# A change to a kernel

A Trainium2 kernel in raw Bass. Each change is traced through the code before it is run; then its result is given, and at the end why.

## The inputs

From the reference program:

~~~python
D_MODEL = 1024
BATCH = 1
SEQ = 256
DEPTH = 1
DEC_BATCH = 8
DEC_SEQ = 8
PAST_LEN = 2048
PAGE_SIZE = 128
MIX_WIDTH = D_MODEL
MOBA_HEADS = 8
MOBA_HEAD_DIM = 64
D_MOBA = MOBA_HEADS * MOBA_HEAD_DIM
MOBA_BLOCK = 256
MOBA_TOPK = 3
Q_BLOCK = 32
ROPE_THETA = 500000.0
ROPE_DIMS = MOBA_HEAD_DIM // 4
GLA_HEADS = 4
GLA_DK = 64
GLA_DV = 128
D_GLA_K = GLA_HEADS * GLA_DK
D_GLA = GLA_HEADS * GLA_DV
GLA_GATE_RANK = 16
GLA_GATE_NORM = 16.0
GLA_CHUNK = 64
D_FF = 2816
N_SUBLAYERS = 3
ALPHA = (2.0 * DEPTH) ** 0.25
BETA = (8.0 * DEPTH) ** -0.25
LN_EPS = 1e-5
RMS_EPS = 1e-6
MIX_COLS = (D_MOBA, D_MOBA, D_MOBA, D_GLA_K, D_GLA_K, D_GLA, D_GLA, GLA_GATE_RANK)
MIX_SPLITS = tuple(int(s) for s in np.cumsum(MIX_COLS)[:-1])
D_MIX_IN = int(sum(MIX_COLS))
kernel_name = 'hybrid_moba_gla_macaron_step'
_drawn_inputs = setup_inputs
def setup_inputs(seed: int = 0) -> dict:
    key = jax.random.key(seed)
    ks = jax.random.split(key, 21)
    n_pages = PAST_LEN // PAGE_SIZE
    n_phys = (DEC_BATCH * n_pages * 5) // 4
    def nrm(k, shape, scale):
        return jax.random.normal(k, shape, jnp.float32) * scale
    page_table = jax.random.permutation(ks[5], n_phys)[:DEC_BATCH * n_pages]
    page_table = page_table.reshape(DEC_BATCH, n_pages).astype(jnp.int32)
    return {
        'x_prompt': nrm(ks[0], (BATCH, SEQ, D_MODEL), 1.0),
        'x_sample': nrm(ks[1], (DEC_BATCH, DEC_SEQ, D_MODEL), 1.0),
        'cache_k': nrm(ks[2], (DEPTH, n_phys, PAGE_SIZE, MOBA_HEADS, MOBA_HEAD_DIM), 1.0),
        'cache_v': nrm(ks[3], (DEPTH, n_phys, PAGE_SIZE, MOBA_HEADS, MOBA_HEAD_DIM), 1.0),
        'state_gla': nrm(ks[4], (DEPTH, DEC_BATCH, GLA_HEADS, GLA_DK, GLA_DV), 1.0),
        'page_table': page_table,
        'c_prompt': nrm(ks[6], (BATCH, D_MODEL), 1.0),
        'c_sample': nrm(ks[7], (DEC_BATCH, D_MODEL), 1.0),
        'w_ada': nrm(ks[8], (DEPTH, D_MODEL, 3 * N_SUBLAYERS * D_MODEL), 0.5 * D_MODEL ** -0.5),
        'b_ada': nrm(ks[9], (DEPTH, 3 * N_SUBLAYERS * D_MODEL), 0.01),
        'ln_g': 1.0 + nrm(ks[10], (DEPTH, N_SUBLAYERS, D_MODEL), 0.01),
        'ln_b': nrm(ks[11], (DEPTH, N_SUBLAYERS, D_MODEL), 0.01),
        'w_ffn1_in': nrm(ks[12], (DEPTH, D_MODEL, 2 * D_FF), D_MODEL ** -0.5),
        'w_ffn1_out': nrm(ks[13], (DEPTH, D_FF, D_MODEL), BETA * D_FF ** -0.5),
        'w_mix_in': nrm(ks[14], (DEPTH, D_MODEL, D_MIX_IN), D_MODEL ** -0.5),
        'w_gk_up': nrm(ks[15], (DEPTH, GLA_GATE_RANK, D_GLA_K), GLA_GATE_RANK ** -0.5),
        'b_gk': nrm(ks[16], (DEPTH, D_GLA_K), 0.1),
        'gla_norm_g': 1.0 + nrm(ks[17], (DEPTH, GLA_DV), 0.01),
        'w_mix_out': nrm(ks[18], (DEPTH, MIX_WIDTH, D_MODEL), BETA * MIX_WIDTH ** -0.5),
        'w_ffn2_in': nrm(ks[19], (DEPTH, D_MODEL, 2 * D_FF), D_MODEL ** -0.5),
        'w_ffn2_out': nrm(ks[20], (DEPTH, D_FF, D_MODEL), BETA * D_FF ** -0.5),
    }
def setup_inputs(seed=0):
    import zlib
    import numpy as np
    out = dict(_drawn_inputs(seed))
    spreads = {}
    factors = {'ln_g': 3.106, 'gla_norm_g': 200.0, 'cache_v': 15.89, 'ln_b': 5.512, 'cache_k': 4.979}
    for name, (base, spread) in spreads.items():
        noise = np.random.default_rng([zlib.crc32(name.encode()), seed]).standard_normal(out[name].shape)
        drawn = base * np.exp(spread * noise) if base else spread * noise
        out[name] = __import__('jax').numpy.asarray(drawn.astype(out[name].dtype))
    for name, factor in factors.items():
        out[name] = (out[name] * factor).astype(out[name].dtype)
    return out
~~~

## The kernel

This version passes the check below. Parts that the changes do not touch are left out, as marked.

~~~python
from contextlib import ExitStack
import numpy as np
import concourse.bass as bass
from concourse import mybir
F32 = mybir.dt.float32
F32R = mybir.dt.float32r
I32 = mybir.dt.int32
ALU = mybir.AluOpType
ACT = mybir.ActivationFunctionType
X_AXIS = mybir.AxisListType.X
P = 128
D = 1024
KT = D // P
S = 256
NB, T = 8, 8
NS = NB * T
# ... lines 17 to 21 left out
HP = H // 2
GH, GK, GV = 4, 64, 128
GP = GH // 2
# ... lines 25 to 32 left out
NM = 9
NC = 1 + NB
# ... lines 35 to 53 left out
    if MO <= n < MO + 2:
        return 32
    return 32 * sum(1 for m in range(n % R, n + 1, R) if not MO <= m < MO + 2)
def is_ada(n):
# ... lines 58 to 63 stand in the diff
def wbuf(n):
    return WPOS[n] % 2
def before_refill(n):
    return WSLOTS[WPOS[n] - 2] + 1 if WPOS[n] >= 2 else 0
# ... lines 68 to 143 left out
    queue, last, buf, before = [(MI + x) % R for x in range(R)] + [IN_H], {}, [], []
# ... lines 145 to 175 left out
def v_index(i, bi, g):
    return 8 * i + 4 * bi + g
def shape_constants():
# ... lines 179 to 185 stand in the diff
    rot = np.zeros((P, P))
    for m in range(P):
        d = m % HD
# ... lines 189 to 192 left out
    parts["rot"] = rot
    half = 8
    inv = np.float32(500000.0) ** (-np.arange(half, dtype=np.float32) / np.float32(half))
    pos = np.concatenate([np.arange(S), np.tile(PAST + np.arange(T), NB)]).astype(np.float32)
    ang = (pos[None, :] * inv.astype(np.float32)[:, None]).astype(np.float32)
    cos, sin = np.ones((P, N)), np.zeros((P, N))
    for m in range(P):
        if m % HD < 16:
            cos[m], sin[m] = np.cos(ang[m % 8]), np.sin(ang[m % 8])
    parts["cos"], parts["sin"] = cos, sin
    q = p[:, None]
    c1 = np.where(np.arange(P)[None] <= q, 0.0, NEG)
    c2 = np.where(np.arange(S)[None] <= q + P, 0.0, NEG)
    parts["causal"] = np.concatenate([c1, c2], 1)
    c_, bi_, hh_, t_ = p // 32, p // 16 % 2, p // 8 % 2, p % 8
    own = np.full((P, NPAIR, NS), NEG)
# ... lines 209 to 212 left out
    parts["own"] = own.reshape(P, -1)
    f = np.arange(4 * HD)[None]
    parts["diag"] = ((f // P == bi_[:, None]) & (f // HD % 2 == hh_[:, None])).astype(float)
    f = np.arange(HP * 2 * T)[None]
    parts["sel"] = ((f // 16 == c_[:, None]) & (f // 8 % 2 == bi_[:, None]) & (f % 8 == t_[:, None])).astype(float)
    tie = (np.arange(NBLK)[None, :] < np.arange(NBLK)[:, None]).astype(float)
    parts["tie"] = np.broadcast_to(tie.reshape(1, -1), (P, NBLK * NBLK))
    reset = np.ones((P, N))
    reset[:, [0] + [S + T * b for b in range(NB)]] = 0.0
    parts["reset"] = reset
# ... lines 223 to 226 left out
    parts["gmask"] = np.stack(masks, 1).reshape(P, -1).astype(float)
    parts["bmask"] = (np.arange(NB)[None] == q // T).astype(float)
    at, out = {}, []
    w = 0
    for name, a in parts.items():
        at[name] = (w, w + a.shape[1])
# ... lines 233 to 235 left out
CAT, CTAB = shape_constants()
# ... lines 237 to 243 left out
NPRM = _r
def layer_kernel(nc, a, o):
    ctx = ExitStack()
    with ctx:
        def sb(name, shape, dt=F32, where=ctx):
            return where.enter_context(nc.sbuf_tensor(name, shape, dt))
        def sem(name):
            return ctx.enter_context(nc.semaphore(name))
        cst = sb("cst", [P, CTAB.shape[1]])
        def C(name, rows=P):
            lo, hi = CAT[name]
            return cst[0:rows, lo:hi]
# ... lines 256 to 262 left out
        PT = sb("PT", [P, NPAGE, P])
        X = sb("X", [P, KT, N])
        Z = sb("Z", [P, KT, N])
# ... lines 266 to 270 left out
        mod = sb("mod", [P, NM * KT, NC])
        cpk = sb("cpk", [P, KT, 32])
        arow = sb("arow", [P, 2, 256])
        affine = sb("affine", [P, KT, NC])
        prmT = sb("prmT", [P, NPRM])
# ... lines 276 to 302 left out
        B = [ctx.enter_context(nc.psum_tensor(f"B{i}", [P, 512], F32)) for i in range(8)]
# ... lines 304 to 322 left out
        def page_at(b, j):
            if b == IN_H:
                half = (pages_h, pages_l)[j // 2][:, HP:KT, :].rearrange("p c n -> p (c n)")
# ... lines 326 to 358 left out
        prob_own, PT_own, om = arow[:, 0, 0:P], arow[:, 0, P:2 * P], arow[:, 1, :]
# ... lines 360 to 365 left out
        own_mask = C("own").rearrange("p (i s) -> p i s", i=NPAIR)
        tie_mask = C("tie").rearrange("p (n m) -> p n m", n=NBLK)
        gmask = C("gmask").rearrange("p (l i) -> p l i", l=5)
        landed = [sem(f"landed_{i}") for i in range(R)]
        landed_mo = [sem(f"landed_mo_{i}") for i in range(2)]
        page_landed = [sem(f"page_landed_{i}") for i in range(GROUPS + 3)]
        hi_ready, lo_ready = sem("hi_ready"), sem("lo_ready")
        used = sem("used")
        s_c, s_prm, s_x, s_cst = sem("c_landed"), sem("prm_landed"), sem("x_landed"), sem("cst_landed")
        s_early = sem("early_cst_landed")
        s_gla, s_pg = sem("gla_landed"), sem("pages_landed")
        act_step, dve_step, pool_step = sem("act_step"), sem("dve_step"), sem("pool_step")
# ... lines 378 to 384 stand in the diff
        mean_ready, d_ready, sq_ready, sq_used = sem("mean_ready"), sem("d_ready"), sem("sq_ready"), sem("sq_used")
        std_ready = sem("std_ready")
        rg_hi, rg_lo, mi_sig = sem("rg_hi"), sem("rg_lo"), sem("mi_sig")
        roped, mod_ready = sem("roped"), sem("mod_ready")
        new_ready = sem("new_ready")
        ps_max, ps_exp, ps_norm, po_hi = sem("ps_max"), sem("ps_exp"), sem("ps_norm"), sem("po_hi")
        g_abs, g_ln, g_D, g_e, g_qk = sem("g_abs"), sem("g_ln"), sem("g_D"), sem("g_e"), sem("g_qk")
        g_eb, kd_diff, g_kd, kd_ready, att_ready = (sem("g_eb"), sem("kd_diff"), sem("g_kd"), sem("kd_ready"),
                                                    sem("att_ready"))
        go_sq, go_r, go_o, go_hi, go_done = sem("go_sq"), sem("go_r"), sem("go_o"), sem("go_hi"), sem("go_done")
        x_scaled, x_final, rows_zero = sem("x_scaled"), sem("x_final"), sem("rows_zero")
        sp_half, km_ready = sem("sp_half"), sem("km_ready")
        q_zero, q_ready, pad_zero = sem("q_zero"), sem("q_ready"), sem("pad_zero")
        tp_filled, tp_act, tp_dve = sem("tp_filled"), sem("tp_act"), sem("tp_dve")
        s_out, own_ready, bias_ready, exp_done = sem("s_out"), sem("own_ready"), sem("bias_ready"), sem("exp_done")
        rinv_ready, v_used, pv_out, om_ready = sem("rinv_ready"), sem("v_used"), sem("pv_out"), sem("om_ready")
        late_copied, mo_whole = sem("late_copied"), sem("mo_whole")
        o_hi, s_act, s_dve = sem("o_hi"), sem("s_act"), sem("s_dve")
        y_T, y_act, y_dve, y_stored, stored = sem("y_T"), sem("y_act"), sem("y_dve"), sem("y_stored"), sem("stored")
        MEAN, VAR = B[7][:, 0:N], B[3][:, 0:N]
        Y_BANKS = [B[4], B[5], B[6], B[0], B[1], B[2]]
        Y_GROUPS = [(half, t) for half in range(2) for t in range(3)]
# ... lines 407 to 425 left out
        def _(sp):
# ... lines 427 to 449 left out
            def load_wide(t, src, c):
# ... lines 451 to 453 left out
                for ks in (slice(0, 4), slice(4, 8)):
                    sp.dma_start(dst[:, ks, :], src[:, ks, bass.ds(c, 256)]).then_inc(landing(t.n0), 16)
            def load_ada(n):
                turn, half = divmod(ADA_AT[n], 2)
                pair = PAIR_AT[turn]
# ... lines 459 to 464 left out
            def load_ffn_in(t, src, c):
# ... lines 466 to 468 left out
                for h in range(2):
                    sp.dma_start(dst[:, h, :, :], src[:, :, h, bass.ds(c, P)]).then_inc(landed[t.n0 % R], 16)
# ... lines 471 to 553 left out
        def _(pe):
            ident = C("ident")
# ... lines 556 to 598 left out
            def early_slot(k):
                t = At(MO + k)
                vh, vl = split_view(wh, t.n0, "wide"), split_view(wl, t.n0, "wide")
                parts = [(c, 0, N) for c in range(HP, KT)] + [(c, 0, S) for c in range(HP)]
                wait_high(t)
                for h in range(2):
                    for c, lo, hi in parts:
                        out, w = B[MO_BANKS[k] + h][:, lo:hi], vh[:, c, h * P:(h + 1) * P]
                        pe.matmul(out, w, Hh[:, c, lo:hi], start=(c == HP), stop=False)
                        pe.matmul(out, w, Hl[:, c, lo:hi], start=False, stop=False)
                wait_low(t)
                for h in range(2):
                    for c, lo, hi in parts:
                        pe.matmul(B[MO_BANKS[k] + h][:, lo:hi], vl[:, c, h * P:(h + 1) * P], Hh[:, c, lo:hi],
# ... lines 613 to 622 left out
            def turn_late(k):
                pe.wait_ge(late_copied, k + 1)
                for h in range(2):
                    m = pe.matmul(B[MO_BANKS[k] + h][:, S:N], arow[0:NS, k, h * P:(h + 1) * P], ident[0:NS, 0:NS],
                                  start=False, stop=True)
                m.then_inc(mo_whole, 1)
            def hidden_slot(t, half, bank):
                vh, vl = split_view(wh, t.n0, "ffn_out"), split_view(wl, t.n0, "ffn_out")
                wait_high(t)
                ks = range(11 * half, 11 * half + 11)
                product(B[bank][:, 0:N], t, [vh[:, k, :] for k in range(11)], [vl[:, k, :] for k in range(11)],
                        [Gh[:, k, :] for k in ks], [Gl[:, k, :] for k in ks],
                        half == 0, half == 1, False).then_inc(used, 1)
# ... lines 636 to 654 stand in the diff
                    for j in range(4):
                        if j % 2 == 0:
                            pe.wait_ge(out_read, i * 2 + (read + j // 2 - 1))
                        hidden_slot(At(base + j, i, 4), j % 2, j // 2)
            def keep_busy(bank, n):
                for _ in range(n):
                    pe.matmul(bank[:, :], ident, cst[:, 0:512], start=True, stop=True)
            def norm_mean(s):
# ... lines 663 to 665 left out
                pe.matmul(MEAN, C("mean"), zsum[:, :], start=True, stop=False)
                pe.wait_ge(z_ready, KT * s + KT - 1)
                pe.matmul(MEAN, C("mean"), Z[:, KT - 2, :], start=False, stop=False)
                pe.wait_ge(z_ready, KT * s + KT)
                pe.matmul(MEAN, C("mean"), Z[:, KT - 1, :], start=False, stop=True).then_inc(mean_ready, 1)
            def norm_var(s):
                for j in range(4):
                    pe.wait_ge(sq_ready, 4 * s + j + 1)
                    for k in range(2):
                        m = pe.matmul(VAR, C("mean"), sq[:, j % 2, k, :], start=(j == 0 and k == 0),
                                      stop=(j == 3 and k == 1))
                    m.then_inc(sq_used, 1)
            def x_tile(k):
# ... lines 679 to 682 left out
                for t, (t0, tn) in enumerate(TILES):
                    m = pe.transpose(B[(2 + k) % 4][:, t0:t0 + tn], xn[0:tn, t, k * P:(k + 1) * P],
                                     ident[0:tn, 0:tn])
# ... lines 686 to 688 left out
            for k in range(KT):
                m = pe.transpose(B[0][:, NC * k:NC * (k + 1)], crow[:, k * P:(k + 1) * P], ident[0:NC, 0:NC])
            m.then_inc(c_T, 1)
            pe.wait_ge(c_ready, 1)
            for k in range(8):
                ada_slot(A1 + k)
                if k == 4:
                    pe.wait_ge(s_prm, 16 * len(PRM_ROWS))
                    pe.transpose(B[1][:, 0:NPRM], prow[:, :], ident[0:NPRM, 0:NPRM]).then_inc(prm_T, 1)
                    pe.wait_ge(s_x, 32)
                if k >= 4:
# ... lines 700 to 710 stand in the diff
                    pe.wait_ge(out_read, i * 2 + (READ["F1"] + j - 1))
                    if i == 0 and j == 0:
                        first_slot(At(F1), "ffn_in", 0, 0)
                    else:
# ... lines 715 to 722 stand in the diff
                ada_slot(A2 + k)
                if k == 1:
                    norm_mean(0)
# ... lines 726 to 733 stand in the diff
                n, m = FILL_AT[key], BEFORE[FILL_AT[key]]
                if m is not None:
                    if on_act(FILLS[m]):
# ... lines 737 to 748 left out
            def turn_keys(i, j, bi):
                at = wait_pages(("k", i, j, bi))
                for p in range(4):
                    bank = turn_bank(("k", i, j, bi, p))
                    for c in range(HP):
                        m = pe.transpose(bank[:, c * P:(c + 1) * P], at[p][:, c * P:(c + 1) * P], ident)
# ... lines 755 to 765 left out
            def own_scores(i):
                bank = turn_bank(("own", i))
                for bi in range(2):
                    for c in range(HP):
                        m = pe.matmul(bank[32 * c:32 * c + 32, 0:NS], Qz[:, 2 * i + bi, c, :], knew[:, c, :],
                                      start=(bi == 0), stop=(bi == 1))
                m.then_inc(tp_filled, 1)
            def turn_probs(i):
                for q in range(5):
                    bank = turn_bank(("p", i, q))
                    pe.wait_ge(exp_done, 9 * i + min(2 * q + 2, 9))
                    if q < 4:
                        for p in range(4):
                            at = (4 * q + p) * P
                            m = pe.transpose(bank[:, p * P:(p + 1) * P], prob[:, at:at + P], ident)
                    else:
                        m = pe.transpose(bank[:, 0:P], prob_own, ident)
                    m.then_inc(tp_filled, 1)
            def values(i, bi, g):
                out = B[OB][:, bi * P:(bi + 1) * P]
                at = wait_pages(("v", i, g, bi))
# ... lines 787 to 804 left out
            def pick_heads(i):
                bank = turn_bank(("pick", i))
# ... lines 807 to 811 left out
            def prompt_scores(h):
                bank = turn_bank(("ps", h))
# ... lines 814 to 816 left out
                pe.matmul(bank[:, P:3 * P], q[:, P:S], k_[:, 0:S], start=True, stop=True).then_inc(tp_filled, 1)
            def turn_prompt(h):
                bank = turn_bank(("pt", h))
# ... lines 820 to 823 left out
            def prompt_values(c):
                bank = turn_bank(("po", c))
# ... lines 826 to 833 left out
            def level(lv):
# ... lines 835 to 837 left out
                for t in tiles:
                    t0 = TILES[t][0]
                    i0 = t0 if lv < 5 else P
                    for h in range(GH):
                        rows = slice(GK * (h % 2), GK * (h % 2) + GK)
                        at = 256 * t + h // 2 * P
# ... lines 844 to 874 left out
            def group_mean(h):
                bank = turn_bank(("gm", h))
                pe.wait_ge(go_sq, h + 1)
                pe.matmul(bank[:, 0:N], C("gmean"), gsq[h], start=True, stop=True).then_inc(tp_filled, 1)
            def turn_kd():
                bank = turn_bank(("kd", 0))
                pe.wait_ge(kd_ready, 1)
                for t in range(2):
                    for c in range(GP):
                        m = pe.transpose(bank[:, 256 * t + c * P:256 * t + (c + 1) * P],
                                         tK[:, c, t * P:(t + 1) * P], ident)
                m.then_inc(tp_filled, 1)
                bank = turn_bank(("kd", 1))
                for c in range(GP):
                    m = pe.transpose(bank[0:NS, c * P:(c + 1) * P], tK[:, c, S:N], ident)
                m.then_inc(tp_filled, 1)
            def state_prompt():
                bank = turn_bank(("sp",))
                wait_act(("kd", 0))
                for c in range(GP):
                    cs = slice(c * 256, (c + 1) * 256)
                    for t in range(2):
                        m = pe.matmul(bank[:, cs], kdn[:, t, c * P:(c + 1) * P], vgn[:, t, cs], start=(t == 0),
                                      stop=(t == 1))
                m.then_inc(tp_filled, 1)
            def state_sample(b):
                bank = turn_bank(("ss", b))
                pe.wait_ge(km_ready, b + 1)
                for c in range(GP):
                    cs = slice(c * 256, (c + 1) * 256)
                    m = pe.matmul(bank[:, cs], kdm[:, b % 2, c * P:(c + 1) * P], vgn[0:NS, 2, cs],
                                  start=True, stop=True)
                m.then_inc(tp_filled, 1)
            def mix(k):
# ... lines 909 to 926 left out
                if k == 15:
                    state_prompt()
                if 16 <= k <= 19:
# ... lines 930 to 935 stand in the diff
                for k in range(KT):
                    pe.matmul(rg[0:RANK, 0:N], wrgh[:, k, :], Hh[:, k, :], start=(k == 0), stop=False)
                    pe.matmul(rg[0:RANK, 0:N], wrgh[:, k, :], Hl[:, k, :], start=False, stop=False)
                    m = pe.matmul(rg[0:RANK, 0:N], wrgl[:, k, :], Hh[:, k, :], start=False, stop=(k == KT - 1))
# ... lines 940 to 946 stand in the diff
            def rotate(c):
                pe.wait_ge(out_read, READ["MI"] + c // 2 + 1)
                pe.matmul(turn_bank(("rot", c))[:, 0:N], C("rot"), M[:, c, :], start=True, stop=True
                          ).then_inc(tp_filled, 1)
            def turn_back(name, base):
                for t, (t0, tn) in enumerate(TILES):
                    bank = turn_bank((name, t))
                    for x in range(4):
                        m = pe.transpose(bank[0:tn, x * P:(x + 1) * P], M[:, base + x, t0:t0 + tn], ident)
# ... lines 956 to 1080 left out
            keep_busy(B[2], 6)
            for n, (half, t) in enumerate(Y_GROUPS):
                t0, tn = TILES[t]
                for k in range(4 * half, 4 * half + 4):
                    if t == 0:
                        pe.wait_ge(x_final, k + 1)
                    m = pe.transpose(Y_BANKS[n][0:tn, (k % 4) * P:(k % 4 + 1) * P], X[:, k, t0:t0 + tn], ident)
                m.then_inc(y_T, 1)
        @block.scalar
        def _(act):
            step = Steps(act, act_step)
            def act_(out, in_, func=ACT.Copy, **kw):
                return act.activation(out, in_, func, **kw)
# ... lines 1094 to 1099 left out
            def round_input(s, lo=0, hi=KT):
                src = scaled if s else Z
                act.wait_ge(hs_ready, s + 1 + (1 if s or lo else 0))
                act_(Hh[:, lo:hi, S:N], src[:, lo:hi, S:N]).then_inc(hh_ready, 1)
                for k in range(lo, hi):
                    act.wait_ge(h_ready, KT * s + k + 1)
                    if s:
                        act_(Hh[:, k, 0:S], src[:, k, 0:S], ACT.Identity, bias=mod[:, 3 * s * KT + k, 0:1]
                             ).then_inc(hh_ready, 1)
                    else:
                        act_(Hh[:, k, 0:S], src[:, k, 0:S]).then_inc(hh_ready, 1)
# ... lines 1111 to 1116 left out
            def norm_root(s):
                act.wait_ge(sq_used, 4 * s + 4)
                act_(rstd[:, :], VAR, ACT.Sqrt, bias=C("eps")).then_inc(std_ready, 1)
            act.dma_start(crow[0:1, :], a["c_prompt"]).then_inc(s_c, 16)
            act.dma_start(crow[1:NC, :], a["c_sample"]).then_inc(s_c, 16)
# ... lines 1122 to 1124 left out
            act.wait_ge(c_T, 1)
            act.wait_ge(c_zero, 1)
            act_(cpk[:, :, 0:NC], B[0][:, 0:NC * KT].rearrange("p (k c) -> p k c", k=KT)).then_inc(c_ready, 1)
            def ada_rows(pair, last):
# ... lines 1129 to 1135 stand in the diff
                if k == 4:
                    ada_rows(2, A1 + 5)
                act.wait_ge(x_T, k + 1)
                act_(X[:, k, :], B[(2 + k) % 4][:, 0:N]).then_inc(x_copied, 1)
# ... lines 1140 to 1219 left out
            def level_exps(lv):
                act.wait_ge(g_D, lv + 1)
                ns = N if lv == 0 else S
                act_(tE[:, :, 0:ns], (tD if lv == 0 else tE)[:, :, 0:ns], ACT.Exp, scale=1 / 16).then_inc(act_step, 1)
# ... lines 1224 to 1226 left out
                act_(tD[:, :, 0:ns], tD[:, :, 0:ns], ACT.Exp, scale=-1 / 16).then_inc(g_e, 1)
            def mix(k):
# ... lines 1229 to 1236 left out
                if k == 4:
                    act_(eb, bb[:, :, S:N], ACT.Exp, scale=1 / 16).then_inc(g_eb, 1)
                if k == 13:
                    act.wait_ge(kd_diff, 1)
                    act_(tE[:, :, :], tD[:, :, :], ACT.Exp, scale=-1 / 16).then_inc(g_kd, 1)
# ... lines 1242 to 1251 left out
                if k == 15:
                    wait_fill(("sp",))
                    src = tb(("sp",)).rearrange("p (c h v) -> p c h v", c=GP, h=2)
                    act_(stp[0:GK, :, :], src[0:GK, :, 0, :]).then_inc(sp_half, 1)
                    act_(stp[GK:P, :, :], src[GK:P, :, 1, :]).then_inc(tp_act, 1)
                if k == 16:
                    act.wait_ge(tp_dve, dve_through(FILL_AT[("gm", GH - 1)]))
                    step(act_(gv, gv, ACT.Ln))
                    act_(gv, gv, ACT.Exp, scale=-0.5).then_inc(go_r, 1)
# ... lines 1261 to 1270 left out
            for n in range(12):
# ... lines 1272 to 1284 left out
                if n == 1:
                    act.wait_ge(g_abs, 1)
                    step(act_(tK[:, :, :], tE[:, :, :], ACT.Exp, scale=-1.0))
                    act_(tQ[:, :, :], tK[:, :, :], ACT.Ln, bias=1.0).then_inc(g_ln, 1)
# ... lines 1289 to 1398 left out
            for k in range(KT):
                act.wait_ge(x_scaled, k + 1)
                b = PRM_AT["ln_b"] + 2 * KT + k
                act_(X[:, k, :], X[:, k, :], ACT.Identity, bias=prmT[:, b:b + 1]).then_inc(x_final, 1)
            for n in Y_ON_ACT:
                half, t = Y_GROUPS[n]
                tn = TILES[t][1]
                act.wait_ge(y_T, n + 1)
                act_(xn[0:tn, t, 512 * half:512 * (half + 1)], Y_BANKS[n][0:tn, :]).then_inc(y_act, 1)
        @block.vector
        def _(dve):
# ... lines 1410 to 1412 left out
            def low(t):
                n = t.n0
                dve.wait_ge(hi_ready, t(split_through))
                if before_refill(n):
                    dve.wait_ge(used, before_refill(n))
# ... lines 1418 to 1427 stand in the diff
            def gate_vec(m, w):
                v = mod[:, m * KT:(m + 1) * KT, :]
                step(dve.tensor_scalar(v, v, 1.0, w, ALU.add, ALU.mult))
            def samples(m):
                return mod[:, m * KT:(m + 1) * KT, 1:NC].unsqueeze(3).broadcast_to([P, KT, NB, T])
            def fuse_affine(s):
                sc, sh = mod[:, (3 * s + 1) * KT:(3 * s + 2) * KT, :], mod[:, 3 * s * KT:(3 * s + 1) * KT, :]
                lo = (s - 1) * KT
                g, b = [prmT[:, PRM_AT[name] + lo:PRM_AT[name] + lo + KT].unsqueeze(2).broadcast_to([P, KT, NC])
                        for name in ("ln_g", "ln_b")]
                step(dve.tensor_tensor(affine[:, :, :], sc, b, ALU.mult))
                step(dve.tensor_tensor(sh, sh, affine[:, :, :], ALU.add))
                step(dve.tensor_tensor(sc, sc, g, ALU.mult))
            def modulate(s, lo=0, hi=KT):
                dst = scaled if s else Z
                ds = dst[:, lo:hi, S:N].rearrange("p k (b t) -> p k b t", b=NB)
                src = (Z if s else X)[:, lo:hi, S:N]
                if s:
                    r = rstd[:, S:N].unsqueeze(1).broadcast_to([P, KT, NS])
                    step(dve.tensor_tensor(dst[:, :, S:N], src, r, ALU.mult))
                    src = dst[:, :, S:N]
                step(dve.tensor_tensor(ds, src.rearrange("p k (b t) -> p k b t", b=NB), samples(3 * s + 1)[:, lo:hi],
                                       ALU.mult))
                dve.tensor_tensor(ds, ds, samples(3 * s)[:, lo:hi], ALU.add).then_inc(hs_ready, 1)
                def prompt(k):
                    sc = mod[:, (3 * s + 1) * KT + k, 0:1]
# ... lines 1454 to 1456 left out
                    else:
                        m = dve.tensor_scalar(dst[:, k, 0:S], X[:, k, 0:S], sc, mod[:, k, 0:1], ALU.mult, ALU.add)
                    m.then_inc(h_ready, 1)
                def rest(k):
                    dve.wait_ge(hh_ready, rounded(s, k))
                    hh = f32(Hh[:, k, 0:S])
                    if s:
                        m = dve.scalar_tensor_tensor(out=Hl[:, k, 0:S], in0=dst[:, k, 0:S],
                                                     scalar=mod[:, 3 * s * KT + k, 0:1], in1=hh, op0=ALU.add,
# ... lines 1466 to 1469 left out
                prompt(lo)
                prompt(lo + 1)
                dve.wait_ge(hs_ready, s + 1 + (1 if s or lo else 0))
                dve.wait_ge(hh_ready, rounded(s, lo) - 1)
                dve.tensor_tensor(Hl[:, lo:hi, S:N], dst[:, lo:hi, S:N], f32(Hh[:, lo:hi, S:N]), ALU.subtract
                                  ).then_inc(hl_ready, 1)
                for k in range(lo, hi):
                    dve.wait_ge(h_ready, KT * s + k + 1)
                    rest(k)
                    if k + 2 < hi:
                        prompt(k + 2)
            def stream(s, k):
                g, b = PRM_AT["ln_g"] + s * KT + k, PRM_AT["ln_b"] + s * KT + k
                step(dve.scalar_tensor_tensor(out=X[:, k, :], in0=Z[:, k, :], scalar=prmT[:, g:g + 1], in1=rstd[:, :],
                                              op0=ALU.mult, op1=ALU.mult))
                step(dve.tensor_scalar(X[:, k, :], X[:, k, :], prmT[:, b:b + 1], None, ALU.add))
            def residual(k, bank, g, last, done):
                one = lambda v: v.rearrange("p o n -> p (o n)")
                if isinstance(k, int):
                    zk, xk = Z[:, k, :], X[:, k, :]
                    gp, gs = mod[:, g * KT + k, 0:1], mod[:, g * KT + k, 1:NC]
                else:
                    zk, xk = one(Z[:, bass.ds(k, 1), :]), one(X[:, bass.ds(k, 1), :])
                    gp = one(mod[:, bass.ds(k + g * KT, 1), 0:1])
                    gs = one(mod[:, bass.ds(k + g * KT, 1), 1:NC])
                step(dve.tensor_scalar(zk[:, 0:S], bank[:, 0:S], gp, None, ALU.mult))
                m = dve.tensor_tensor(zk[:, S:N].rearrange("p (b t) -> p b t", b=NB),
                                      bank[:, S:N].rearrange("p (b t) -> p b t", b=NB),
                                      gs.unsqueeze(2).broadcast_to([P, NB, T]), ALU.mult)
# ... lines 1499 to 1503 left out
                dve.scalar_tensor_tensor(out=zk, in0=xk, scalar=ALPHA, in1=zk, op0=ALU.mult, op1=ALU.add
                                         ).then_inc(z_ready, 1)
            def norm(s, between=lambda: None):
                two = lambda v: v.unsqueeze(1).broadcast_to([P, 2, N])
# ... lines 1508 to 1515 left out
            def hidden(k, j, read):
# ... lines 1517 to 1521 left out
                else:
                    gh, gl = [v[:, bass.ds(k, 1), :].rearrange("p o n -> p (o n)") for v in (Gh, Gl)]
                step(dve.tensor_copy(gh, hf[:, j, :]))
# ... lines 1525 to 1550 stand in the diff
            fuse_affine(1)
            dve.wait_ge(s_gla, 32)
            dve.wait_ge(rg_hi, 1)
            dve.tensor_tensor(wrgl[:, :, :], wrg[:, :, :], f32(wrgh[:, :, :]), ALU.subtract).then_inc(rg_lo, 1)
# ... lines 1555 to 1558 left out
                        residual(i * 2 + j // 2, B[j // 2], 2, True, i * 2 + (READ["O1"] + j // 2 + 1))
                    if 4 * i + j < 14:
                        low(At(O1 + j + 2, i, 4))
            norm(0)
# ... lines 1563 to 1570 stand in the diff
            fuse_affine(2)
            def wait_fill(key):
                dve.wait_ge(tp_filled, FILL_AT[key] + 1)
            def wait_act(key):
# ... lines 1575 to 1584 left out
            def block_values(i, j):
                dve.wait_ge(s_out, 2 * (4 * i + j) + 2)
                src = B[j % 2][:, :].rearrange("p (n k) -> p n k", n=2)
                dve.tensor_reduce(gate[:, 2 * j:2 * j + 2], src, X_AXIS, ALU.add).then_inc(dve_step, 1)
                step.k += 1
                dve.tensor_reduce(bmax[:, 2 * j:2 * j + 2], src, X_AXIS, ALU.max).then_inc(s_dve, 1)
            def own(i):
# ... lines 1592 to 1594 left out
                dve.tensor_tensor(dst, tb(("own", i))[:, 0:NS], own_mask[:, i, :], ALU.add).then_inc(tp_dve, 1)
                dve.wait_ge(tp_dve, dve_through(n))
                dve.tensor_reduce(bmax[:, NBLK:NBLK + 1], dst, X_AXIS, ALU.max).then_inc(own_ready, 1)
            def choose(i):
# ... lines 1599 to 1601 left out
                gm = gate.unsqueeze(1).broadcast_to([P, NBLK, NBLK])
                gn = gate.unsqueeze(2).broadcast_to([P, NBLK, NBLK])
# ... lines 1604 to 1606 left out
                step(dve.tensor_tensor(wins, wins, ties, ALU.add))
                step(dve.tensor_reduce(rank, wins, X_AXIS, ALU.add))
                step(dve.tensor_scalar(rank, rank, TOPK - 0.5, NEG, ALU.is_gt, ALU.mult))
                step(dve.tensor_tensor(bmax[:, 0:NBLK], bmax[:, 0:NBLK], rank, ALU.add))
                step(dve.tensor_reduce(mneg, bmax, X_AXIS, ALU.max))
# ... lines 1612 to 1614 left out
                dve.tensor_scalar(nbias[:, 0:NBLK], rank, nbias[:, NBLK:NBLK + 1], None, ALU.add
# ... lines 1616 to 1621 left out
            def probs_dve(i, q):
# ... lines 1623 to 1625 left out
                if q < 4:
                    dst, src = PT[:, 4 * q:4 * q + 4, :], tb(("p", i, q)).rearrange("p (k s) -> p k s", k=4)
                else:
                    dst, src = PT_own, tb(("p", i, q))[:, 0:P]
                dve.tensor_copy(dst, src).then_inc(tp_dve, 1)
# ... lines 1631 to 1642 left out
            def prompt_max(h):
# ... lines 1644 to 1648 left out
                dve.tensor_tensor(pr, tb(("ps", h))[:, 0:3 * P], C("causal"), ALU.add).then_inc(tp_dve, 1)
                dve.wait_ge(tp_dve, dve_through(n))
                dve.tensor_reduce(m_[:, 0:1], pr[:, 0:P], X_AXIS, ALU.max).then_inc(dve_step, 1)
# ... lines 1652 to 1691 left out
            def level_masks(lv):
                mk = gmask[:, lv, :].unsqueeze(1).unsqueeze(1).broadcast_to([P, 2, GP, P])
                dst = att[:, 0:2, :, :]
                for odd in range(2):
                    n = FILL_AT[("ga", lv, odd)]
                    wait_fill(("ga", lv, odd))
                    src = tb(("ga", lv, odd)).rearrange("p (t h i) -> p t h i", t=2, h=GP)
                    to = (masked if lv else dst).rearrange("p t (h two) i -> p two t h i", two=2)[:, odd]
                    dve.tensor_tensor(to, src, mk, ALU.mult).then_inc(tp_dve, 1)
                    dve.wait_ge(tp_dve, dve_through(n))
                if lv == 0:
                    mk = gmask[0:NS, 0, 0:NS].unsqueeze(1).broadcast_to([NS, GP, NS])
                    for odd in range(2):
                        wait_fill(("ga2", odd))
                        src = tb(("ga2", odd))[0:NS, 0:2 * P].rearrange("p (h i) -> p h i", h=GP)[:, :, 0:NS]
                        to = att[0:NS, 2, :, 0:NS].rearrange("p (h two) i -> p two h i", two=2)[:, odd]
                        dve.tensor_tensor(to, src, mk, ALU.mult).then_inc(tp_dve, 1)
                    dve.wait_ge(tp_dve, dve_through(FILL_AT[("ga2", 1)]))
                    dve.sem_inc(att_ready, 1)
                else:
                    dve.tensor_tensor(dst, dst, masked, ALU.add).then_inc(att_ready, 1)
# ... lines 1713 to 1730 left out
            def state_new(b):
                wait_fill(("ss", b))
                src = tb(("ss", b)).rearrange("p (c h v) -> p c h v", c=GP, h=2)
# ... lines 1734 to 1740 left out
            def mix(k):
# ... lines 1742 to 1749 left out
                if k == 12:
# ... lines 1751 to 1757 left out
                    dve.tensor_tensor(tD[:, :, S:N].rearrange("p c (b t) -> p c b t", b=NB), bs,
                                      bs[:, :, :, T - 1:T].broadcast_to([P, 2, NB, T]), ALU.subtract).then_inc(kd_diff, 1)
# ... lines 1760 to 1796 left out
            def rope(c):
                wait_fill(("rot", c))
                dve.tensor_tensor(hf[:, 1, :], tb(("rot", c))[:, 0:N], C("sin"), ALU.mult).then_inc(tp_dve, 1)
                step(dve.tensor_tensor(M[:, c, :], M[:, c, :], C("cos"), ALU.mult))
                dve.wait_ge(tp_dve, dve_through(FILL_AT[("rot", c)]))
                dve.tensor_tensor(M[:, c, :], M[:, c, :], hf[:, 1, :], ALU.add).then_inc(roped, 1)
# ... lines 1803 to 1911 left out
            for k in range(2):
                dve.wait_ge(used, MO + k + 1)
                dve.tensor_copy(arow[0:NS, k, :], late_out(k)).then_inc(late_copied, 1)
# ... lines 1915 to 1956 left out
            for n, (half, t) in enumerate(Y_GROUPS):
                if n not in Y_ON_ACT:
                    tn = TILES[t][1]
                    dve.wait_ge(y_T, n + 1)
                    dve.tensor_copy(xn[0:tn, t, 512 * half:512 * (half + 1)], Y_BANKS[n][0:tn, :]).then_inc(y_dve, 1)
        @block.gpsimd
        def _(pool):
            step = Steps(pool, pool_step)
            pool.memset(cpk[:, :, :], 0.0).then_inc(c_zero, 1)
# ... lines 1966 to 1987 left out
            pool.wait_ge(ada_comb, 18)
# ... lines 1989 to 2034 left out
~~~

## The check

Each version is built for the chip and then run in the instruction-level simulator with its race detector on. The run must end, and the outputs must be finite and agree with the reference within bounds. A version can fail by a data race, a semaphore race, a deadlock, NaN or inf, wrong values, a read of memory that it has not written, or a refusal by the build. The simulator fills memory that was never written with NaN and refuses most reads of bytes that still belong to an earlier tile.

## Change 1, to the kernel above

~~~diff
--- before.py
+++ after.py
@@ -58,6 +58,9 @@
     return n < F1 or (F1 <= n < O1 and (n - F1) % 2 == 1) or A2 <= n < MI
 ADA_AT = {n: m for m, n in enumerate([n for n in range(END) if is_ada(n)])}
 PAIR_AT = [0, 2, 1, 3] + list(range(4, 18))
+ADA_PAIRS = len(PAIR_AT)
+def ada_bank(pair):
+    return 6 if pair == ADA_PAIRS - 1 else 4 + pair % 2
 WSLOTS = [n for n in range(END) if not is_ada(n)]
 WPOS = {n: i for i, n in enumerate(WSLOTS)}
 PARTS = [0 if is_ada(n) else 1 for n in range(END)]
@@ -179,7 +182,6 @@
     p = np.arange(P)
     parts = {}
     parts["ident"] = np.eye(P)
-    parts["comb"] = (np.arange(NC)[None] == p[:, None] % 32).astype(float)
     parts["mean"] = np.full((P, P), 1.0 / D)
     parts["gmean"] = np.full((P, P), 1.0 / GV)
     parts["eps"] = np.full((P, 1), LN_EPS)
@@ -378,7 +380,7 @@
         c_sig, c_silu, c_T, c_ready, c_zero = sem("c_sig"), sem("c_silu"), sem("c_T"), sem("c_ready"), sem("c_zero")
         prm_T, x_T, x_copied = sem("prm_T"), sem("x_T"), sem("x_copied")
         out_read = sem("out_read")
-        ada_row, ada_comb = sem("ada_row"), sem("ada_comb")
+        ada_row, ada_comb, ada_sum = sem("ada_row"), sem("ada_comb"), sem("ada_sum")
         hs_ready, h_ready, hh_ready, hl_ready = sem("hs_ready"), sem("h_ready"), sem("hh_ready"), sem("hl_ready")
         sig_ready, g_ready = sem("sig_ready"), sem("g_ready")
         z_ready, zsum_ready = sem("z_ready"), sem("zsum_ready")
@@ -636,19 +638,18 @@
             def ada_slot(n):
                 pair, half = divmod(ADA_AT[n], 2)
                 v = raw[:, n % R, :].rearrange("p (k f) -> p k f", k=4)
-                if half == 0 and pair >= 2:
-                    pe.wait_ge(ada_row, pair - 1)
+                if half == 0 and 2 <= pair < ADA_PAIRS - 1:
+                    pe.wait_ge(ada_sum, pair - 1)
                 pe.wait_ge(landed[n % R], landed_need(n))
                 for k in range(4):
-                    m = pe.matmul(B[4 + pair % 2][32 * k:32 * k + 32, :], cpk[:, 4 * half + k, :], v[:, k, :],
+                    m = pe.matmul(B[ada_bank(pair)][32 * k:32 * k + 32, :], cpk[:, 4 * half + k, :], v[:, k, :],
                                   start=(half == 0), stop=(half == 1))
                 m.then_inc(used, 1)
-            def ada_turn(pair, bank, tile):
+            def ada_turn(pair):
                 pe.wait_ge(ada_row, pair + 1)
                 for h in range(4):
-                    col = NC * (tile + h)
-                    m = pe.matmul(B[bank][:, col:col + NC], arow[:, h // 2, h % 2 * P:(h % 2 + 1) * P],
-                                  C("comb"), start=True, stop=True)
+                    m = pe.transpose(B[ada_bank(pair)][:, h * P:(h + 1) * P],
+                                     arow[:, h // 2, h % 2 * P:(h % 2 + 1) * P], ident)
                 m.then_inc(ada_comb, 1)
             def hidden_out(base, read):
                 for i in range(4):
@@ -700,11 +701,11 @@
                     x_tile(2 * (k - 4))
                     x_tile(2 * (k - 4) + 1)
                 if k in (2, 4, 6):
-                    ada_turn(k // 2 - 1, 7 if k == 6 else 6, 4 * PAIR_AT[k // 2 - 1])
+                    ada_turn(k // 2 - 1)
                 if k < 4:
                     keep_busy(B[0], 2)
-            ada_turn(3, 7, 4 * PAIR_AT[3])
-            keep_busy(B[4], 2)
+            ada_turn(3)
+            keep_busy(B[6], 2)
             pe.wait_ge(x_copied, KT)
             for i in range(11):
                 for j in range(2):
@@ -715,8 +716,8 @@
                         pair_slot(At(F1 + 4 * i + 2 * j), "ffn_in", 2 * j)
                     ada_slot(F1 + 4 * i + 2 * j + 1)
                     if i >= 1 and j == 0:
-                        ada_turn(3 + i, 7, 4 * (i - 1))
-            ada_turn(14, 7, 40)
+                        ada_turn(3 + i)
+            ada_turn(14)
             pe.wait_ge(g_ready, FC)
             hidden_out(O1, READ["O1"])
             for k in range(6):
@@ -726,8 +727,8 @@
                 if k == 2:
                     norm_var(0)
                 if k in (2, 4):
-                    ada_turn(15 + k // 2 - 1, 6, 16 + 2 * k - 4)
-            ada_turn(17, 6, 24)
+                    ada_turn(15 + k // 2 - 1)
+            ada_turn(17)
             keep_busy(B[2], 3)
             pe.wait_ge(out_read, READ["MI"])
             def turn_bank(key):
@@ -930,6 +931,7 @@
                     state_sample(2 * (k - 16))
                     state_sample(2 * (k - 16) + 1)
             def gates():
+                pe.wait_ge(mod_ready, 1)
                 pe.wait_ge(rg_hi, 1)
                 pe.wait_ge(rg_lo, 1)
                 rg = turn_bank(("rg",))
@@ -940,7 +942,6 @@
                 m.then_inc(tp_filled, 1)
             def gates_up():
                 wait_act(("rg",))
-                pe.wait_ge(mod_ready, 1)
                 for c in range(GP):
                     pe.matmul(turn_bank(("z", c))[:, 0:N], wgk[:, c * P:(c + 1) * P], hf[0:RANK, 0, :], start=True,
                               stop=True).then_inc(tp_filled, 1)
@@ -1129,7 +1130,7 @@
                 act.wait_ge(used, last + 1)
                 if pair >= 1:
                     act.wait_ge(ada_comb, pair)
-                act_(arow[:, :, :].rearrange("p a f -> p (a f)"), B[4 + pair % 2][:, :]).then_inc(ada_row, 1)
+                act_(arow[:, :, :].rearrange("p a f -> p (a f)"), B[ada_bank(pair)][:, :]).then_inc(ada_row, 1)
             ada_rows(0, A1 + 1)
             ada_rows(1, A1 + 3)
             for k in range(KT):
@@ -1418,10 +1419,15 @@
                 dst = low_mo if n == MO + 1 else wl[:, wbuf(n), :]
                 dve.tensor_tensor(dst, raw_view(n), f32(wh[:, wbuf(n), :]), ALU.subtract
                                   ).then_inc(lo_ready, 1)
-            def add_bias(bank, col, lo, hi):
-                src = B[bank][:, col:col + NC * (hi - lo)].rearrange("p (m c) -> p m c", c=NC)
-                bias = prmT[:, lo:hi].unsqueeze(2).broadcast_to([P, hi - lo, NC])
-                step(dve.tensor_tensor(mod[:, lo:hi, :], src, bias, ALU.add))
+            def strip_sum(pair):
+                dve.wait_ge(ada_comb, pair + 1)
+                src = B[ada_bank(pair)][:, :].rearrange("p (h s c) -> p h c s", h=4, s=4)[:, :, 0:NC, :]
+                at = 4 * PAIR_AT[pair]
+                dve.tensor_reduce(mod[:, at:at + 4, :], src, X_AXIS, ALU.add).then_inc(ada_sum, 1)
+            def bias_of(lo, hi):
+                return prmT[:, lo:hi].unsqueeze(2).broadcast_to([P, hi - lo, NC])
+            def add_bias(lo, hi):
+                step(dve.tensor_tensor(mod[:, lo:hi, :], mod[:, lo:hi, :], bias_of(lo, hi), ALU.add))
             def scale_vec(m):
                 v = mod[:, m * KT:(m + 1) * KT, :]
                 step(dve.tensor_scalar(v, v, 1.0, None, ALU.add))
@@ -1525,26 +1531,32 @@
                 dve.tensor_tensor(gl, hf[:, j, :], f32(gh), ALU.subtract).then_inc(g_ready, 1)
             dve.wait_ge(c_sig, 1)
             dve.tensor_tensor(crow[:, :], crow[:, :], csig[:, :], ALU.mult).then_inc(c_silu, 1)
+            strip_sum(0)
             dve.wait_ge(prm_T, 1)
             dve.tensor_copy(prmT[:, :], B[1][:, 0:NPRM]).then_inc(out_read, 1)
             dve.wait_ge(out_read, 1)
             for lo, hi in ((0, KT // 2), (KT // 2, KT)):
-                dve.wait_ge(ada_comb, 4 if lo else 2)
-                add_bias(7 if lo else 6, NC * lo, lo, hi)
-                add_bias(7 if lo else 6, NC * (KT + lo), KT + lo, KT + hi)
+                for pair in ((2, 3) if lo else (1,)):
+                    strip_sum(pair)
+                dve.wait_ge(ada_sum, 4 if lo else 2)
                 scale = mod[:, KT + lo:KT + hi, :]
-                step(dve.tensor_scalar(scale, scale, 1.0, None, ALU.add))
+                step(dve.scalar_tensor_tensor(out=scale, in0=scale, scalar=1.0, in1=bias_of(KT + lo, KT + hi),
+                                              op0=ALU.add, op1=ALU.add))
+                add_bias(lo, hi)
                 dve.wait_ge(x_copied, hi)
                 modulate(0, lo, hi)
             low(At(F1))
             low(At(F1 + 2))
             for i in range(11):
                 for j in range(2):
+                    if i >= 1 and j == 1:
+                        strip_sum(3 + i)
                     dve.wait_ge(sig_ready, i * 2 + (j + 1))
                     hidden(i * 2 + j, j, i * 2 + (READ["F1"] + j + 1))
                     low(At(F1 + 2 * j + 4 if 2 * i + j < 20 else O1 + j, i if 2 * i + j < 20 else 0, 4))
-            dve.wait_ge(ada_comb, 15)
-            add_bias(7, 0, 2 * KT, 60)
+            strip_sum(14)
+            dve.wait_ge(ada_sum, 15)
+            add_bias(2 * KT, 60)
             gate_vec(2, 0.5)
             scale_vec(4)
             gate_vec(5, 1.0)
@@ -1563,8 +1575,10 @@
             modulate(1)
             low(At(MI))
             low(At(MI + 1))
-            dve.wait_ge(ada_comb, 18)
-            add_bias(6, 16 * NC, 60, 72)
+            for pair in range(15, ADA_PAIRS):
+                strip_sum(pair)
+            dve.wait_ge(ada_sum, ADA_PAIRS)
+            add_bias(60, 72)
             dve.sem_inc(mod_ready, 1)
             scale_vec(7)
             gate_vec(8, 0.5)
~~~

### Trace

1. The diff, hunk by hunk.
- `ada_bank(pair)`: bank 6 for pair 17, otherwise 4 + pair % 2; `ADA_PAIRS` = 18.
- The `comb` constant is dropped, so later `cst` columns move down by 9.
- New semaphore `ada_sum`.
- `ada_slot`: waits on `ada_sum` instead of `ada_row`, uses the new bank, and has no wait for pair 17. `ada_turn`: four transposes of `arow` into the pair's own bank.
- PE A1, F1 and A2: new `ada_turn` calls; `keep_busy` moves from B[4] to B[6].
- `mod_ready` wait: from `gates_up` to the head of `gates`.
- ACT `ada_rows`: reads `ada_bank(pair)`.
- DVE: `strip_sum` reduces the bank into `mod`, `add_bias` works in place on `mod`, and the scale bias is fused. Sums are placed at the start, in F1, after F1 and after `modulate(1)`.

2. Shapes and arithmetic. `arow` is [128, 2, 256]; `arow[:, h // 2, ...]` is [128, 128], and its transpose fills columns 128h..128h+127. The four transposes cover exactly 512 fp32, one 2 KiB bank. Column 32s + c of block h holds row 32s + c of `arow`, which is strip s, batch c. The view `"p (h s c) -> p h c s"` with h=4, s=4 gives c=32; `[:, :, 0:NC, :]` is [128, 4, 9, 4], with steps 128, 1, 32. Reducing X gives [128, 4, 9], the shape of `mod[:, at:at+4, :]`. The old `comb` matmul summed rows with p % 32 == c: the same sum.

3. Are all the bytes defined? `cpk` is [P, KT, 32], zeroed by the pool, with the first 9 columns filled. Each strip writes 32 partitions, four strips 128, so `arow` is written in every row and the identity product meets no NaN. `mod` is first written by `strip_sum`, over four whole tiles. VectorE may read fp32 in PSUM, and the reduce has one PSUM input and an SBUF output. That is legal.

4. Accumulation bits. Could a transpose into the accumulation bank spoil a group? `ada_turn(p)` waits `ada_row` >= p+1, and ACT posts that after `used` shows both halves finished. The bank's group is closed. The next group there begins with `start=(half == 0)` over all 512 columns in each 32-partition strip. The Trainium skill's PSUM page gives the clear as the bank times the quadrants written, so each strip clears its own quadrant and each column is overwritten. Stale bits do not matter.

5. Bank reuse, A1. Pairs 0..3 use 4, 5, 4, 5. Pair 2 half 0 (k=4) waits `ada_sum` >= 1. `ada_turn(0)` was issued at k=2, and DVE's `strip_sum(0)` comes right after `c_silu`, ahead of the `prm_T` wait. This place matters: PE makes `prm_T` only after `ada_slot` at k=4. With the sum after that wait there would be a cycle; it is before it, so no cycle. Pair 3 half 0 (k=6) waits >= 2; `ada_turn(1)` was issued at k=4, and `strip_sum(1)` precedes the first `x_copied` wait. `ada_turn(1)` needs `ada_rows(1, A1 + 3)`, issued by ACT before its X loop. That closes as well.

6. A1, second half. `strip_sum(2)` and `(3)` stand in the lo=4 trip, after `modulate(0, 0, 4)`. Turn 2 is at k=6 and turn 3 after the loop; neither waits on them. The old DVE also waited for `ada_comb` 4 here. Pair 4 half 0, at F1 i=0 j=0, waits `ada_sum` >= 3, which `strip_sum(2)` supplies. Its preceding `first_slot` already needs the inputs of the second half, so DVE gets past this point without `ada_slot` for pair 4.

7. F1 loop. Pair 4+i has half j at trip (i, j). At i=1, j=0: pair 5 waits >= 4, so pair 3 is summed; then `ada_turn(4)`. DVE at (1,1) runs `strip_sum(4)`, needing `ada_comb` 5. PE issues that turn before its (1,1) product, and ACT's row copy does not depend on that product or on DVE's hidden work of (1,1). At i=2, j=0 pair 6 waits >= 5, made at (1,1), after DVE finished `hidden` of (1,0); the `low` in between waits for `used` of a weight slot of trip i=1, j=0, two weight slots back and already issued. At i=10, pair 14 waits >= 13, made at (9,1) by `strip_sum(12)`. `strip_sum(13)` follows at (10,1), and `strip_sum(14)` after the loop matches `ada_turn(14)`.

8. A2. Pair 15 half 0 (bank 5) waits >= 14: pair 13 summed. Pair 16 (bank 4, k=2) waits >= 15: pair 14 summed before O1 on DVE. Pair 17 (bank 6, k=4) waits for nothing. Would bank 5 or 6 be in use? Pair 15's sum is read only after `modulate(1)`, in bank 5, which nobody overwrites in A2. Bank 6's previous write in the printed code is `keep_busy(B[6], 2)` on the same PE queue; O1 uses B[0] and B[1], norm uses B[7] and B[3]. No reader of bank 6 is outstanding. If pair 17 had waited for sum 16, it would have waited for a sum that stands behind `modulate(1)` on DVE; the exemption avoids that.

9. `keep_busy(B[6], 2)`: at B[4] it would have overwritten pair 2's turned values while DVE reads them. At B[6] there is no reader. `cst[:, 0:512]`: ident, mean, gmean and eps end at 385 instead of 394, and `rot` then reaches 513, so the read ends inside `rot` both ways if no part stands in the omitted lines. The slice of the early constant load is left out; the printed lines show no use of `C("comb")` remaining.

10. MI. DVE now reads banks 4, 5 and 6 until `mod_ready`, where ACT's reads used to be the last of 4 and 5. PE writes by `turn_bank` must follow. `gates` now begins with `pe.wait_ge(mod_ready, 1)` ahead of its `turn_bank(("rg",))`, and every later write on the PE queue follows that wait. The call order and the banks of MI products before `gates` are left out; the ACT work at n=1 depends on `g_abs`, which needs the gates, so they are early. Can the wait deadlock? `mod_ready` needs turns 15..17, all issued earlier by PE, `modulate(1)`, which needs norm and ACT rounding, and `low(At(MI))` and `low(At(MI + 1))`, which need the loads and ACT's high parts of those weight slots, but no MI product. It does not.

11. Indices. `PAIR_AT` 0, 2, 1, 3 puts pair 0 at 0..3, pair 1 at 8..11, pair 2 at 4..7, pair 3 at 12..15. Trip lo=0 uses 0..3 and 8..11: pairs 0, 1. Trip lo=4: pairs 2, 3. `add_bias(16, 60)` follows pairs 4..14 (16..59); `add_bias(60, 72)` follows 15..17. Each tile gets its bias once; scale gets 1 + bias by the fused op, and `prmT` is complete by the `out_read` wait.

12. Same-engine hazards. A reduce followed by a read of `mod` on DVE needs a wait, by the VectorE page of the Trainium skill. `dve.wait_ge(ada_sum, 2)`, 4, 15 and 18 stand before each bias op, and the bias ops go through `step`. `ada_sum` is incremented only by DVE and `ada_comb` only by PE, so no wait has two possible sources. The pool's wait for `ada_comb` 18 still marks the last `arow` read.

13. Weighing. No fault is established. The riskiest new access is DVE's late read of banks 4 to 6 by `strip_sum(15..17)` against MI fills, closed by the moved `mod_ready` wait, subject to the omitted order of PE calls. Next is the `ada_sum` cycle at k=4, closed by `strip_sum(0)` ahead of `dve.wait_ge(prm_T, 1)`. The forecast is a pass.

Verdict before the run: it passes the check (chance of passing: 84 in 100).

### Result

The version passed the check. It also gave the right result on a Trainium2 chip.

## Why change 1 passed

A near version deadlocked:

~~~text
DeadlockException: Deadlock detected!
simulate(): machine quiescent with 13 timeline(s) still parked — deadlock:
  Core 0: DVE waits for PE, PE waits for DVE.
  Core 0: DVE is stuck at I-10234 (TensorCopy, kernel.py:1535): prm_T (Sem131) is 0 and must be >= 1. PE I-2432 (Matmult, kernel.py:698) would add 1, but comes 5 instructions after I-2426, where PE is stuck.
  Core 0: PE is stuck at I-2426 (EventSemaphore, just before kernel.py:645): ada_sum (Sem137) is 0 and must be >= 1. DVE I-10237 (TensorReduce, kernel.py:1426) would add 1, but comes 2 instructions after I-10234, where DVE is stuck; 17 more instructions would add to it.
[cut]
~~~

From that version to this one:

~~~diff
--- before.py
+++ after.py
@@ -1532,10 +1532,11 @@
             dve.wait_ge(c_sig, 1)
             dve.tensor_tensor(crow[:, :], crow[:, :], csig[:, :], ALU.mult).then_inc(c_silu, 1)
+            strip_sum(0)
             dve.wait_ge(prm_T, 1)
             dve.tensor_copy(prmT[:, :], B[1][:, 0:NPRM]).then_inc(out_read, 1)
             dve.wait_ge(out_read, 1)
             for lo, hi in ((0, KT // 2), (KT // 2, KT)):
-                strip_sum(2 if lo else 0)
-                strip_sum(3 if lo else 1)
+                for pair in ((2, 3) if lo else (1,)):
+                    strip_sum(pair)
                 dve.wait_ge(ada_sum, 4 if lo else 2)
                 scale = mod[:, KT + lo:KT + hi, :]
~~~

`ada_slot` now waits on DVE's reduction: pair 2's first half, at k = 4, needs `pe.wait_ge(ada_sum, pair - 1)`, that is one sum. PE issues the `prm_T` transpose only after that same `ada_slot(A1 + 4)`. DVE must therefore finish sum 0 before it waits for `prm_T`. The line `strip_sum(0)`, ahead of `dve.wait_ge(prm_T, 1)`, does this. Its own need, `ada_comb` >= 1, is met by `ada_turn(0)` at k = 2, after `ada_rows(0, A1 + 1)`, and neither needs `prm_T`.

The near version ran sum 0 inside the `lo` loop, after the `prm_T` wait. Its message shows that cycle: DVE is stuck at I-10234, the `TensorCopy` that needs `prm_T`, whose producer I-2432 follows I-2426 on PE. PE is stuck at I-2426 on `ada_sum`, whose producer I-10237, a `TensorReduce`, follows I-10234 on DVE.

The deciding rule comes from code and message: an engine's queue holds everything behind an unmet wait, so a producer must not sit behind a wait that needs its own consumer's later work. Sum 1 may stay after the wait, because pair 3 needs it only at k = 6, past the transpose. The late bank reads rest on the `mod_ready` wait moved to the head of `gates`; a version without that move was not run.

The trace in hindsight. The forecast was right. Step 5 decided it: it placed `strip_sum(0)` against the `prm_T` transpose at k = 4 and foresaw the cycle that the near version met. The counts hold on recount: pair 2 waits for 1 sum, pair 3 for 2, pair 14 for 13, pair 16 for 15; tiles 16 to 59 come from pairs 4 to 14, and 60 to 71 from pairs 15 to 17. Step 10 rested on left-out lines for the order of the PE calls before `gates`, and step 9 on the unseen parts of the constant table and its early load. The simulator pass settles both doubts for the checker; the right result on the chip agrees.

To carry over. When a PE wait is moved from an ACT step to a new DVE step so that a PSUM bank can be reused, place that DVE step ahead of any DVE wait whose producer stands behind the changed PE wait. Check this at every reuse of each bank, here first at k = 4 for bank 4 and k = 6 for bank 5.
